# A change to a kernel

A Trainium2 kernel in Tile. Each change is traced through the code before it is run; then its result is given, and at the end why.

## The inputs

From the reference program:

~~~python
D_MODEL = 2048
BATCH = 1
SEQ = 256
DEPTH = 1
D_SSM = 1024
SSM_GROUP = 16
N_SSM_GROUPS = D_SSM // SSM_GROUP
SSM_STATE = 64
DT_MIN = 1e-3
DT_MAX = 1e-1
N_HEADS = 8
HEAD_DIM = 128
D_ATT = N_HEADS * HEAD_DIM
Q_BLOCK = 128
N_BRANCHES = 2
D_IN_PROJ = D_SSM + 3 * D_ATT + N_BRANCHES * D_MODEL
N_EXPERT_GROUPS = 4
EXPERTS_PER_GROUP = 8
N_EXPERTS = N_EXPERT_GROUPS * EXPERTS_PER_GROUP
TOP_K_IN_GROUP = 2
D_FF_EXPERT = 512
EPS = 1e-6
kernel_name = "hybrid_s5_stickbreaking_hmoe_block"
~~~

The reference program's inputs, by name, type and shape:

~~~text
x: float32 [1, 256, 2048]
attn_norm_g: float32 [1, 2048]
w_in: float32 [1, 2048, 8192]
lambda_re: float32 [1, 64, 64]
lambda_im: float32 [1, 64, 64]
log_dt: float32 [1, 64]
ssm_b_re: float32 [1, 64, 64, 16]
ssm_b_im: float32 [1, 64, 64, 16]
ssm_c_re: float32 [1, 64, 16, 64]
ssm_c_im: float32 [1, 64, 16, 64]
ssm_d: float32 [1, 1024]
w_glu: float32 [1, 1024, 1024]
q_norm_g: float32 [1, 128]
k_norm_g: float32 [1, 128]
w_branch_ssm: float32 [1, 1024, 2048]
w_branch_att: float32 [1, 1024, 2048]
w_out: float32 [1, 2048, 2048]
ffn_norm_g: float32 [1, 2048]
router_group_w: float32 [1, 2048, 4]
router_group_b: float32 [1, 4]
router_expert_w: float32 [1, 2048, 32]
router_expert_b: float32 [1, 32]
expert_w_gate: float32 [1, 32, 2048, 512]
expert_w_up: float32 [1, 32, 2048, 512]
expert_w_down: float32 [1, 32, 512, 2048]
~~~

## The kernel

This version passes the check below. Parts that the changes do not touch are left out, as marked.

~~~python
import math
from contextlib import ExitStack
import concourse.bass as bass
import concourse.tile as tile
from concourse import mybir
from concourse._compat import with_exitstack
from concourse.masks import make_identity
F32 = mybir.dt.float32
F32R = mybir.dt.float32r
I32 = mybir.dt.int32
AF = mybir.ActivationFunctionType
OP = mybir.AluOpType
AX = mybir.AxisListType
PSUM = bass.MemoryType.PSUM
P = 128
T = 256
D = 2048
EPS = 1e-6
NE = 32
CAP = 32
BIG = 1.0e4
NEG = -1.0e30
MAGIC = 12582912.0
class Meter:
    def __init__(self, eng, load, key):
        self.eng, self.load, self.key = eng, load, key
# ... lines 27 to 54 left out
def hybrid_block(ctx, tc, A, out):
    nc = tc.nc
    load = {"vec": 0.0, "act": 0.0, "pe": 0.0}
    vec = Meter(nc.vector, load, "vec")
# ... lines 59 to 61 left out
    U = [ctx.enter_context(tc.tile_pool(name=f"u{i}", bufs=1)) for i in range(10)]
    def unit(i, shape, dt, name):
        return U[i].tile(shape, dt, name=name, tag="u")
    def slot(h, shape, dt, name):
        return U[6].tile(shape, dt, name=name, tag=f"h{h}")
    cp = ctx.enter_context(tc.tile_pool(name="cp", bufs=1))
    wctx = ExitStack()
    wp = wctx.enter_context(tc.tile_pool(name="wp", bufs=3))
    pacc = ctx.enter_context(tc.tile_pool(name="pacc", bufs=4, space=PSUM))
    pbg = ctx.enter_context(tc.tile_pool(name="pbg", bufs=2, space=PSUM))
    ctx.enter_context(tc.manual_schedule())
    def acc_tile(name="acc"):
        return pacc.tile([P, 512], F32, name=name, tag="acc")
    def bg_tile(k):
        return pbg.tile([P, 512], F32, name="bg" + "ab"[k], tag="bg" + "ab"[k])
    blocks = []
    def add_block(src, nk, begin, mm, fin):
        blocks.append((src, nk, begin, mm, fin))
    subs = []
    raw_t, hl_t = {}, {}
    def dma(i):
        if i >= len(subs):
            return
        src, s = subs[i][:2]
        raw_t[i] = wp.tile([P, 2, 512], F32, name="raw", tag="raw")
        sp.dma_start(raw_t[i], src[:, 2 * s:2 * s + 2, :])
    def split(i):
        if i >= len(subs):
            return
        raw = raw_t.pop(i)
        h = wp.tile([P, 2, 512], F32R, name="wh", tag="wh")
        l = wp.tile([P, 2, 512], F32R, name="wl", tag="wl")
        act.copy(h, raw)
        vec.tensor_tensor(l, raw, h, op=OP.subtract)
        hl_t[i] = (h, l)
    xh = unit(0, [P, 16, T], F32R, "xh")
    xl = unit(1, [P, 16, T], F32R, "xl")
    xT = unit(4, [P, 16, T], F32, "xT")
    g1 = cp.tile([P, 16], F32, name="g1")
    small = cp.tile([P, 3, 32], F32, name="lamdt")
    dsk = cp.tile([P, 8], F32, name="dsk")
    qkg = cp.tile([P, 2], F32, name="qkg")
    g2 = cp.tile([P, 16], F32, name="g2")
    wrg = cp.tile([P, 16, 36], F32, name="wrg")
    rbias = cp.tile([P, 36], F32, name="rbias")
    ident = cp.tile([P, P], F32, name="ident")
    make_identity(nc, ident)
    ones = cp.tile([P, P], F32, name="ones")
    pool.memset(ones, 1.0)
    uge = cp.tile([P, P], F32, name="uge")
    pool.affine_select(out=uge, in_=ones, pattern=[[-1, P]], compare_op=OP.is_ge, fill=0.0,
                       base=0, channel_multiplier=1)
    ult = cp.tile([P, P], F32, name="ult")
    pool.affine_select(out=ult, in_=ones, pattern=[[1, P]], compare_op=OP.is_gt, fill=0.0,
                       base=0, channel_multiplier=-1)
    nmask = cp.tile([P, P], F32, name="nmask")
    pool.memset(nmask, 0.0)
    pool.affine_select(out=nmask, in_=nmask, pattern=[[1, P]], compare_op=OP.is_gt, fill=NEG,
                       base=0, channel_multiplier=-1)
    iota = cp.tile([P, 32], F32, name="iota")
    pool.iota(iota, pattern=[[1, 32]], base=0, channel_multiplier=0, allow_small_or_imprecise_dtypes=True)
    iotan = cp.tile([P, 32], F32, name="iotan")
    vec.tensor_scalar(iotan, iota, -BIG, None, op0=OP.add)
    desc = cp.tile([P, 8], F32, name="desc")
    vec.tensor_scalar(desc, iota[:, 0:8], -1.0, 8.0, op0=OP.mult, op1=OP.add)
    def rsqrt(y, v, t):
        act.activation(t, v, AF.Sqrt)
        vec.reciprocal(y, t)
        vec.tensor_tensor(t, y, y, op=OP.mult)
        vec.tensor_tensor(t, t, v, op=OP.mult)
        vec.tensor_scalar(t, t, -0.5, 1.5, op0=OP.mult, op1=OP.add)
        vec.tensor_tensor(y, y, t, op=OP.mult)
    rstd = cp.tile([P, 2], F32, name="rstd")
    rstdB = cp.tile([P, T], F32, name="rstdB")
    uy = unit(2, [P, 2, 8, T], F32, "uy")
    uT, yT = uy[:, 0], uy[:, 1]
    prog = {"step": 0}
    def b_orient(src, nk, lh, ll, fin, flag=None):
        st = {}
        def begin():
            if flag:
                need(flag)
            st["a"] = [acc_tile() for _ in range(2)]
        def mm(s, h, l):
            for kk in range(2):
                k = 2 * s + kk
                for t in range(2):
                    a = st["a"][t]
                    tt = slice(t * P, t * P + P)
                    pe.matmul(a, lh(k)[:, tt], h[:, kk], start=(k == 0), stop=False)
                    pe.matmul(a, lh(k)[:, tt], l[:, kk], start=False, stop=False)
                    pe.matmul(a, ll(k)[:, tt], h[:, kk], start=False, stop=(k == nk - 1))
        add_block(src, nk, begin, mm, lambda: fin(st["a"]))
    def a_orient(src, nk, rh, rl, fin, banks, flag=None):
        st = {}
        def begin():
            if flag:
                need(flag)
            st["a"] = banks()
        def mm(s, h, l):
            for kk in range(2):
                k = 2 * s + kk
                for m in range(4):
                    a = st["a"][m][:, 0:T]
                    mc = slice(m * P, m * P + P)
                    pe.matmul(a, h[:, kk, mc], rh(k), start=(k == 0), stop=False)
                    pe.matmul(a, h[:, kk, mc], rl(k), start=False, stop=False)
                    pe.matmul(a, l[:, kk, mc], rh(k), start=False, stop=(k == nk - 1))
        add_block(src, nk, begin, mm, lambda: fin(st["a"]))
    acc4 = lambda: [acc_tile() for _ in range(4)]
    bg4 = lambda: [bg_tile(0), bg_tile(0), bg_tile(1), bg_tile(1)]
    def u_fin(n):
        def f(a):
            for m in range(4):
                vec.tensor_tensor(uT[:, 4 * n + m, :], a[m][:, 0:T], rstdB, op=OP.mult)
            if n == 1:
                prog["u"] = True
        return f
    for n in range(2):
        a_orient(A["win"][n], 16, lambda k: xh[:, k], lambda k: xl[:, k], u_fin(n), bg4 if n == 0 else acc4)
    S = {}
    def qkv_fin(which, half):
        def f(a):
            if which == 0 and half == 0:
                S["vq"] = unit(9, [P, 4, 1024], F32, "vq")
                S["qk"] = unit(3, [P, 2, 2, 1024], F32, "qk")
            if which == 2 and half == 0:
                S["v"] = S["vq"][:, 0:2]
            for t in range(2):
                dst = (S["v"][:, t] if which == 2 else S["qk"][:, which, t])[:, 512 * half:512 * half + 512]
                act.activation(dst, a[t], AF.Copy, scale=rstd[:, t:t + 1])
            prog[("qkv", which, half)] = True
        return f
# ... lines 195 to 197 left out
    def gate_fin(which, n):
        def f(a):
            if n == 0:
                need("qkT" if which == 1 else "att")
                S["gate", which] = unit(3 if which == 1 else 4, [P, 2, D], F32, f"gate{which}")
            for t in range(2):
                act.activation(S["gate", which][:, t, 512 * n:512 * n + 512], a[t], AF.Sigmoid,
                               scale=rstd[:, t:t + 1])
        return f
    for n in range(4):
        b_orient(A["win"][12 + n], 16, lambda k: xh[:, k], lambda k: xl[:, k], gate_fin(1, n))
    YA = {}
    def att_fin(n):
        def f(a):
            c = slice(512 * n, 512 * n + 512)
            for t in range(2):
                g = S["gate", 1][:, t, c]
                vec.tensor_tensor(g, a[t], g, op=OP.mult)
        return f
# ... lines 217 to 220 left out
    def glu_fin(n):
        def f(a):
            if n == 0:
                ys = unit(7, [P, 2, 8, T], F32R, "ys")
                S["ys"] = (ys[:, 0], ys[:, 1])
            for m in range(4):
                b = 4 * n + m
                act.activation(uT[:, b], a[m][:, 0:T], AF.Sigmoid)
                vec.tensor_tensor(uT[:, b], uT[:, b], yT[:, b], op=OP.mult)
                act.copy(S["ys"][0][:, b], uT[:, b])
                vec.tensor_tensor(S["ys"][1][:, b], uT[:, b], S["ys"][0][:, b], op=OP.subtract)
        return f
# ... lines 233 to 235 left out
        def f(a):
            c = slice(512 * n, 512 * n + 512)
            if n == 0:
                S["mh"] = unit(0, [P, 16, T], F32R, "mh")
                S["ml"] = unit(1, [P, 16, T], F32R, "ml")
            for t in range(2):
                g = S["gate", 0][:, t, c]
                m = S["gate", 1][:, t, c]
                vec.tensor_tensor(g, a[t], g, op=OP.mult)
                vec.tensor_tensor(m, m, g, op=OP.add)
            for t in range(2):
                later(1, lambda t=t: merge_tr(n, t))
        return f
    def merge_tr(n, t):
        ps = bg_tile(t)
        for i in range(4):
            k = 4 * n + i
            pe.transpose(ps[:, P * i:P * i + P], S["gate", 1][:, t, P * k:P * k + P], ident)
        tt = slice(P * t, P * t + P)
        pv = ps.rearrange("p (i c) -> p i c", i=4)
        act.copy(S["mh"][:, 4 * n:4 * n + 4, tt], pv)
        vec.tensor_tensor(S["ml"][:, 4 * n:4 * n + 4, tt], pv, S["mh"][:, 4 * n:4 * n + 4, tt], op=OP.subtract)
    for n in range(4):
        b_orient(A["wbs"][n], 8, lambda k: S["ys"][0][:, k], lambda k: S["ys"][1][:, k], ssm_fin(n))
    ssq = cp.tile([P, 2, 4], F32, name="ssq")
    def out_fin(n):
        def f(a):
            c = slice(512 * n, 512 * n + 512)
            x2 = S["x2"]
            if n == 0:
                xt2 = unit(2, [P, 4, 4, T], F32, "xt2")
                S["xt2"] = [xt2[:, i] for i in range(4)]
                S["lg"] = [bg_tile(1), bg_tile(1)]
            for t in range(2):
                vec.tensor_tensor(x2[:, t, c], x2[:, t, c], a[t], op=OP.add)
            for t in range(2):
                later(1, lambda t=t: x2_tr(n, t))
            for t in range(2):
                later(2, lambda t=t: route_mm(n, t))
        return f
    def x2_tr(n, t):
        ps = bg_tile(0)
        for i in range(4):
            k = 4 * n + i
            pe.transpose(ps[:, P * i:P * i + P], S["x2"][:, t, P * k:P * k + P], ident)
        act.copy(S["xt2"][n][:, :, P * t:P * t + P], ps.rearrange("p (i c) -> p i c", i=4))
        junk = slot(n, [P, 512], F32, "junk")
        act.activation(junk, S["x2"][:, t, 512 * n:512 * n + 512], AF.Square, accum_out=ssq[:, t, n:n + 1])
    def route_mm(n, t):
        for i in range(4):
            k = 4 * n + i
            pe.matmul(S["lg"][t][:, 0:36], S["xt2"][n][:, i, P * t:P * t + P], wrg[:, k], start=(k == 0), stop=(k == 15))
    for n in range(4):
        b_orient(A["wout"][n], 16, lambda k: S["mh"][:, k], lambda k: S["ml"][:, k], out_fin(n))
    for bi, (src, nk, begin, mm, fin) in enumerate(blocks):
        for s in range(nk // 2):
            subs.append((src, s, nk, begin, mm, fin))
    def x_prep(c):
        ks = slice(4 * c, 4 * c + 4)
        for k in range(4 * c, 4 * c + 4):
            vec.tensor_scalar(xT[:, k], xT[:, k], g1[:, k:k + 1], None, op0=OP.mult)
        act.copy(xh[:, ks], xT[:, ks])
        vec.tensor_tensor(xl[:, ks], xT[:, ks], xh[:, ks], op=OP.subtract)
# ... lines 299 to 311 left out
    BC = unit(8, [P, 8, 32, 16], F32, "BC")
    xtok = unit(3, [P, 2, D], F32, "xtok")
    def side_loads():
        pool.dma_start(BC[:, 0:4], A["bc"])
        pool.dma_start(dsk, A["ssm_d"])
        pool.dma_start(qkg, A["qkg"])
        pool.dma_start(g2, A["g2"])
        pool.dma_start(wrg, A["wr"])
        pool.dma_start(rbias, A["rb"])
        prog["side"] = True
    rtmp = cp.tile([P, 3, 2], F32, name="rtmp")
    def init_stats():
        pool.dma_start(small, A["lamdt"])
        pool.dma_start(xtok[:, 0], A["x"][0])
        yield 0
        yield 0
        pool.dma_start(xtok[:, 1], A["x"][1])
        yield 0
        yield 0
        side_loads()
        yield 0
        for t in range(2):
            act.activation(xtok[:, t], xtok[:, t], AF.Square, accum_out=rtmp[:, 0, t:t + 1])
        vec.tensor_scalar(rtmp[:, 1], rtmp[:, 0], 1.0 / D, EPS, op0=OP.mult, op1=OP.add)
        rsqrt(rstd, rtmp[:, 1], rtmp[:, 2])
        yield 2.0
        ps = acc_tile()
        for t in range(2):
            pe.transpose(ps[:, P * t:P * t + P], rstd[:, t:t + 1].to_broadcast([P, P]), ident)
        vec.tensor_copy(rstdB, ps[:, 0:T])
        prog["rsb"] = True
        yield 0.5
        vec.tensor_tensor(wrg, wrg, g2[:, :, None].to_broadcast([P, 16, 36]), op=OP.mult)
        vec.tensor_scalar(qkg[:, 0:1], qkg[:, 0:1], float(P) ** -0.5, None, op0=OP.mult)
        yield 0.8
    coef = [cp.tile([P, 2, 2, 16], F32, name=f"coef{h}") for h in range(2)]
    prod = [cp.tile([P, 2, 2, 16], F32, name=f"prod{h}") for h in range(2)]
    def scan(Vs):
        at = [1, 1]
        while ("V", 0) not in prog:
            yield 0
        yield -1
        while min(at) < P:
            on = [h for h in range(2) if ("V", h) in prog and at[h] < P]
            for h in on:
                X, c = Vs[h], at[h]
                vec.tensor_tensor(prod[h], X[:, c - 1][:, :, None, :].to_broadcast([P, 2, 2, 16]), coef[h], op=OP.mult)
            for k in range(2):
                for h in on:
                    X, c = Vs[h], at[h]
                    vec.tensor_tensor(X[:, c], X[:, c], prod[h][:, k], op=OP.add)
            for h in on:
                at[h] += 1
            if len(on) == 1:
                load["vec"] += 0.4
            yield 1 if on else 0
        prog["scan"] = True
    def ssm():
        sm = unit(7, [P, 40, 32], F32, "sm")
        smi = cp.tile([P, 32], I32, name="smi")
        cnt = [0]
        def new():
            cnt[0] += 1
            return sm[:, cnt[0] - 1]
        def tt(o, a, b, op):
            vec.tensor_tensor(o, a, b, op=op)
            return o
        def mul(a, b, o=None):
            return tt(new() if o is None else o, a, b, OP.mult)
# ... lines 381 to 406 left out
        act.activation(sh, r, AF.Sin, scale=0.5)
# ... lines 408 to 423 left out
        vec.tensor_scalar(a2i, a2i, 2.0, None, op0=OP.mult)
# ... lines 425 to 431 left out
        def bc(a):
            return a[:, :, None].to_broadcast([P, 32, 16])
        bre, bim, t1, t2 = (BC[:, 4 + i] for i in range(4))
        BBD = unit(9, [P, 4, 32, 32], F32, "BBD")
        CBD = unit(5, [P, 4, 32, 32], F32, "CBD")
        pool.memset(BBD.rearrange("p a b c -> p (a b c)"), 0.0)
        pool.memset(CBD.rearrange("p a b c -> p (a b c)"), 0.0)
        def diag(X, s, g):
            return X[64 * g:64 * g + 64, s, :, 16 * g:16 * g + 16]
        def part(a, g):
            return a[64 * g:64 * g + 64]
        while "side" not in prog:
            yield 0
        Br, Bi, Cr, Ci = (BC[:, i] for i in range(4))
# ... lines 446 to 472 left out
        for g in range(2):
            vec.scalar_tensor_tensor(diag(CBD, 3, g), part(t1, g), -1.0, part(t2, g), op0=OP.mult, op1=OP.subtract)
        yield 2.4
        yield 0
        BT = unit(4, [P, 8, 4, P], F32, "BT")
        for b in range(8):
            ps = bg_tile(1)
            for s in range(4):
                pe.transpose(ps[:, P * s:P * s + P], BBD[:, s, 4 * b:4 * b + 4, :].rearrange("p a c -> p (a c)"), ident)
            act.copy(BT[:, b], ps.rearrange("p (s c) -> p s c", s=4))
            yield 0.7
        CB = cp.tile([P, 8, 32], F32, name="CB")
        ps = bg_tile(1)
        for b in range(8):
            for j in range(4):
                for s in range(2):
                    pe.matmul(ps[32 * j:32 * j + 32, 32 * b:32 * b + 32], BBD[:, s, 4 * b + j], CBD[:, s, 4 * b + j],
                              start=(s == 0), stop=(s == 1), tile_position=(0, 32 * j))
            if b % 4 == 3:
                yield 1.0
        act.copy(CB, ps[:, 0:T].rearrange("p (b c) -> p b c", b=8))
        while "u" not in prog:
            yield 0
        yield 0
        Vs = [unit(7 + h, [P, P, 2, 16], F32, f"Vs{h}") for h in range(2)]
        gens.append(scan(Vs))
        for b in range(8):
            tiles = [bg_tile(0), bg_tile(0), bg_tile(1), bg_tile(1)]
            for ri in range(2):
                for (s, par) in ((2 + ri, 0), (ri, 1)):
                    for j in range(4):
                        js = slice(32 * j, 32 * j + 32)
                        pe.matmul(tiles[j][:, P * ri:P * ri + P], BT[js, b, s], uT[js, b, par::2],
                                  start=(par == 0), stop=(par == 1), tile_position=(32 * j, 0))
            for j in range(4):
                src = tiles[j][:, 0:T].rearrange("p (r c) -> p c r", r=2)
                dst = Vs[b // 4][:, :, :, 4 * (b % 4) + j]
                act.copy(dst, src)
            if b % 4 == 3:
                prog["V", b // 4] = True
            yield 0
        while "scan" not in prog:
            yield 0
        yield 0
        for b in range(8):
            ps = bg_tile(0)
            X = Vs[b // 4]
            for par in (1, 0):
                for si in range(3 if par == 0 else 2):
                    for j in range(4):
                        js = slice(32 * j, 32 * j + 32)
                        i = 4 * (b % 4) + j
                        if par == 1:
                            pe.matmul(ps[js, P:2 * P], CBD[:, si, 4 * b + j], X[:, :, si, i],
                                      start=(si == 0), stop=(si == 1), tile_position=(0, 32 * j))
                        elif si == 0:
                            pe.matmul(ps[js, 0:P], CB[js, b], uT[js, b, 0::2], start=True, stop=False,
                                      tile_position=(32 * j, 32 * j))
                        else:
                            pe.matmul(ps[js, 1:P], CBD[:, 1 + si, 4 * b + j], X[:, 0:P - 1, si - 1, i],
                                      start=False, stop=(si == 2), tile_position=(0, 32 * j))
            pt = lambda a: a.rearrange("p (c t) -> p t c", t=2)
            vec.scalar_tensor_tensor(pt(yT[:, b]), pt(uT[:, b]), dsk[:, b:b + 1],
                                     ps[:, 0:T].rearrange("p (t c) -> p t c", t=2), op0=OP.mult, op1=OP.add)
            yield 0.4
        prog["y"] = True
        zz = unit(5, [P, 2, 8, T], F32R, "zz")
        S["z"] = (zz[:, 0], zz[:, 1])
        c0 = math.sqrt(2.0 / math.pi) * 0.044715
# ... lines 542 to 552 left out
    hst = cp.tile([P, 3, 2, 2, 8], F32, name="hst")
    def attention():
# ... lines 555 to 574 left out
        QT = [slot(h, [P, 2, T], F32, f"qkT{h}") for h in range(8)]
# ... lines 576 to 586 left out
        AT = unit(4, [P, 2, 2, 2, 3, P], F32, "AT")
        gens.insert(0, heads(QT, AT[:, 0], (0, 2)))
        gens.insert(1, heads(QT, AT[:, 1], (4, 6)))
    def heads(QT, at, firsts):
        while ("qkv", 2, 1) not in prog:
            yield 0
        if firsts[0]:
            yield -3
        v = S["v"]
        z, e = at[:, 0], at[:, 1]
        zf, ef = (a.rearrange("p i a b -> p i (a b)") for a in (z, e))
        for h0 in firsts:
            for i in range(2):
                h = h0 + i
                ps = bg_tile(1)
                pe.matmul(ps[:, 0:T], QT[h][:, 1, 0:P], QT[h][:, 0], start=True, stop=True)
                pe.matmul(ps[:, T:T + P], QT[h][:, 1, P:T], QT[h][:, 0, P:T], start=True, stop=True)
                act.copy(zf[:, i, P:T], ps[:, P:T])
                vec.tensor_tensor(z[:, i, 0:3:2], ps[:, 0:384].rearrange("p (a b) -> p a b", a=3)[:, 0:3:2],
                                  nmask[:, None, :].to_broadcast([P, 2, P]), op=OP.add)
                yield 0
            act.activation(ef, zf, AF.Abs)
            act.activation(ef, ef, AF.Exp, scale=-1.0)
            act.activation(ef, ef, AF.Ln, bias=1.0)
            yield -2
            vec.scalar_tensor_tensor(ef, zf, 0.0, ef, op0=OP.max, op1=OP.add)
            yield 0
            for i in range(2):
                ps = bg_tile(0)
                pe.matmul(ps[:, 0:T], uge, ef[:, i, 0:T], start=True, stop=False)
                pe.matmul(ps[:, P:T], ones, ef[:, i, T:384], start=False, stop=True)
                pe.matmul(ps[:, T:384], uge, ef[:, i, T:384], start=True, stop=True)
                vec.tensor_tensor(zf[:, i], zf[:, i], ps[:, 0:384], op=OP.subtract)
                yield 0
            act.activation(ef, zf, AF.Exp)
            yield -2
            ps = bg_tile(1)
            for i in range(2):
                vs = slice(P * (h0 + i), P * (h0 + i) + P)
                pe.matmul(ps[:, T * i:T * i + T], v[:, 0, vs], ef[:, i, 0:T], start=True, stop=False)
                pe.matmul(ps[:, T * i + P:T * i + T], v[:, 1, vs], ef[:, i, T:384], start=False, stop=True)
            for i in range(2):
                y = slot(h0 + i, [P, 2, T], F32R, f"ya{h0 + i}")
                act.copy(y[:, 0], ps[:, T * i:T * i + T])
                vec.tensor_tensor(y[:, 1], ps[:, T * i:T * i + T], y[:, 0], op=OP.subtract)
                YA[h0 + i] = (y[:, 0], y[:, 1])
            yield 0
        if len(YA) == 8:
            prog["att"] = True
    ring = [U[i] for i in (8, 5, 7, 4, 3, 1)]
    pieces = [(e, i) for e in range(NE) for i in range(6)]
    ptile = {}
    nextp = [0]
    def load_piece():
        n = nextp[0]
        if n >= len(pieces):
            return
        e, i = pieces[n]
        tl = ring[n % len(ring)].tile([P, 4, 1024], F32, name="ew", tag="u")
        if i < 4:
            sp.dma_start(tl, A["wgu"][e][:, 4 * i:4 * i + 4, :])
        else:
            sp.dma_start(tl, A["wd"][e][:, 4 * (i - 4):4 * (i - 4) + 4, :])
        ptile[e, i] = tl
        nextp[0] += 1
    gens = [init_stats(), attention(), ssm()]
    pend = []
    def later(d, f):
        pend.append((prog["step"] + d, f))
    def run_pend():
        k = 0
        while k < len(pend):
            if pend[k][0] <= prog["step"]:
                pend.pop(k)[1]()
            else:
                k += 1
    def need(flag):
        while flag not in prog:
            assert gens
            for g in list(gens):
                if next(g, None) is None:
                    gens.remove(g)
    SLACK = 2.0
# ... lines 670 to 673 left out
    for i in range(nsub):
        prog["step"] = i
        src, s, nk, begin, mm, fin = subs[i]
        if i == 7:
            need("rsb")
        if i in (1, 3, 5):
            x_prep((i + 1) // 2)
        split(i + 2)
# ... lines 682 to 711 left out
    wctx.close()
    rt = ctx.enter_context(tc.tile_pool(name="rt", bufs=1, reuse_waits="tile"))
    w2 = ctx.enter_context(tc.tile_pool(name="w2", bufs=1, reuse_waits="tile"))
    ring.append(w2)
    r2 = cp.tile([P, 4, 2], F32, name="r2")
    vec.tensor_reduce(r2[:, 0], ssq, axis=AX.X, op=OP.add)
    vec.tensor_scalar(r2[:, 1], r2[:, 0], 1.0 / D, EPS, op0=OP.mult, op1=OP.add)
    rsqrt(r2[:, 2], r2[:, 1], r2[:, 3])
    rs2 = r2[:, 2]
    lg = rt.tile([P, 2, 36], F32, name="lgs")
    for t in range(2):
        vec.scalar_tensor_tensor(lg[:, t], S["lg"][t][:, 0:36], rs2[:, t:t + 1], rbias, op0=OP.mult, op1=OP.add)
    R1 = rt.tile([P, 12, 2], F32, name="R1")
    R4 = rt.tile([P, 3, 2, 4], F32, name="R4")
    R8 = rt.tile([P, 6, 2, 8], F32, name="R8")
    R32 = rt.tile([P, 5, 2, 4, 8], F32, name="R32")
    def bcl(a, n):
        return a[:, :, None].to_broadcast([P, 2, n])
    def first_max(oh, x, m, tmp, one, n):
        vec.tensor_reduce(m, x, axis=AX.X, op=OP.max)
        vec.tensor_tensor(tmp, x, bcl(m, n), op=OP.is_equal)
        vec.tensor_tensor(tmp, tmp, desc[:, None, 8 - n:8].to_broadcast([P, 2, n]), op=OP.mult)
        vec.tensor_reduce(one, tmp, axis=AX.X, op=OP.max)
        vec.tensor_tensor(oh, tmp, bcl(one, n), op=OP.is_equal)
# ... lines 736 to 747 left out
    vec.scalar_tensor_tensor(el, oh1, NEG, el, op0=OP.mult, op1=OP.add)
# ... lines 749 to 753 left out
    M = R32[:, 1].rearrange("p t g e -> p t (g e)")
# ... lines 755 to 771 left out
    G = R32[:, 2].rearrange("p t g e -> p t (g e)")
# ... lines 773 to 776 left out
    vec.scalar_tensor_tensor(Go, rank, float(CAP), G, op0=OP.is_ge, op1=OP.mult)
    OV = rt.tile([P, 3, 32], F32, name="OV")
# ... lines 779 to 785 left out
    ovn = rt.tile([P, 1], F32, name="ovn")
    vec.tensor_copy(ovn, OV[:, 1, 31:32])
    vec.tensor_tensor(OV[:, 1], OV[:, 1], OV[:, 0], op=OP.mult)
    OL = rt.tile([1, 32, 32], F32, name="OL")
    one_row = lambda a: a[0:1, None, :].to_broadcast([1, 32, 32])
    io1 = rt.tile([1, 32], F32, name="io1")
    vec.tensor_scalar(io1, iota[0:1], 1.0, None, op0=OP.add)
    vec.tensor_tensor(OL, one_row(OV[:, 1]), io1[:, :, None].to_broadcast([1, 32, 32]), op=OP.is_equal)
    vec.tensor_tensor(OL, OL, one_row(iota), op=OP.mult)
    olf = rt.tile([1, 33], F32, name="olf")
    vec.tensor_reduce(olf[:, 1:33], OL, axis=AX.X, op=OP.add)
    vec.tensor_copy(olf[:, 0:1], ovn[0:1])
    oli = rt.tile([1, 33], I32, name="oli")
    vec.tensor_copy(oli, olf)
    accv = unit(0, [P, 2, D], F32, "accv")
    XB = unit(2, [P, 2, 16, P], F32, "XB")
    XE = [None, None]
    SC = [None, None]
    def gather(q):
        EQ = slot(0, [P, 2, 4, 32], F32, "EQ")
        SL = slot(1, [P, 2, P], F32, "SL")
        es = slice(4 * q, 4 * q + 4)
        vec.tensor_tensor(EQ, slotv[:, :, es][:, :, :, None].to_broadcast([P, 2, 4, 32]),
                          iotan[:, None, None, :].to_broadcast([P, 2, 4, 32]), op=OP.is_equal)
        EQf = EQ.rearrange("p t e c -> p t (e c)")
        for t in range(2):
            vec.tensor_scalar(SL[:, t], EQf[:, t], rs2[:, t:t + 1], None, op0=OP.mult)
        vec.tensor_tensor(EQ, EQ, G[:, :, es][:, :, :, None].to_broadcast([P, 2, 4, 32]), op=OP.mult)
        X = XB[:, q % 2]
        for k4 in range(4):
            ps = bg_tile(0)
            for i in range(4):
                k = 4 * k4 + i
                for t in range(2):
                    pe.matmul(ps[:, P * i:P * i + P], x2[:, t, P * k:P * k + P], SL[:, t], start=(t == 0), stop=(t == 1))
            vec.tensor_tensor(X[:, 4 * k4:4 * k4 + 4], ps.rearrange("p (i c) -> p i c", i=4),
                              g2[:, 4 * k4:4 * k4 + 4, None].to_broadcast([P, 4, P]), op=OP.mult)
        ps = bg_tile(1)
        for t in range(2):
            pe.transpose(ps[:, P * t:P * t + P], EQf[:, t], ident)
        sc = slot(2 + q % 2, [P, T], F32, "sc")
        act.copy(sc, ps[:, 0:T])
        XE[q % 2], SC[q % 2] = X, sc
    Y4 = [None]
    def expert(e):
        q, i = divmod(e, 4)
        X = XE[q % 2]
        gu = acc_tile()
        for k in range(16):
            w = ptile[e, k // 4]
            for j in range(4):
                pe.matmul(gu[32 * j:32 * j + 32, 0:T], X[:, k, 32 * i:32 * i + 32], w[:, k % 4, T * j:T * j + T],
                          start=(k == 0), stop=(k == 15), tile_position=(0, 32 * j))
            if k % 4 == 3:
                load_piece()
        sg = slot(4 + e % 2, [P, P], F32, "sg")
        act.activation(sg, gu[:, 0:P], AF.Silu)
        vec.tensor_tensor(sg, sg, gu[:, P:T], op=OP.mult)
        ht = bg_tile(1)
        pe.transpose(ht[:, 0:P], sg, ident)
        hT = slot(6 + e % 2, [P, P], F32, "hT")
        act.copy(hT, ht[:, 0:P])
        dn = acc_tile()
        for j in range(4):
            w = ptile[e, 4 + j // 2].rearrange("p a b -> p (a b)").rearrange("p (j c) -> p j c", j=2)
            for c in range(4):
                pe.matmul(dn[32 * c:32 * c + 32, :], hT[:, 32 * j:32 * j + 32], w[:, j % 2, 512 * c:512 * c + 512],
                          start=(j == 0), stop=(j == 3), tile_position=(0, 32 * c))
            if j % 2 == 1:
                load_piece()
        if i == 0:
            Y4[0] = rt.tile([P, D], F32, name="Y4")
        for c in range(4):
            dst, srcp = Y4[0][32 * i:32 * i + 32, 512 * c:512 * c + 512], dn[32 * c:32 * c + 32, :]
            if c % 2:
                vec.tensor_copy(dst, srcp)
            else:
                act.copy(dst, srcp)
    def scatter(q):
        for t in range(2):
            for n in range(4):
                ps = acc_tile()
                pe.matmul(ps, SC[q % 2][:, P * t:P * t + P], Y4[0][:, 512 * n:512 * n + 512], start=True, stop=True)
                c = slice(512 * n, 512 * n + 512)
                vec.tensor_tensor(accv[:, t, c], (x2 if q == 0 else accv)[:, t, c], ps, op=OP.add)
    while nextp[0] < len(ring):
        load_piece()
    gather(0)
    for e in range(NE):
        expert(e)
        if e % 4 == 2 and e < NE - 4:
            gather(e // 4 + 1)
        if e % 4 == 3:
            scatter(e // 4)
    XO = unit(3, [P, 16, T], F32, "XO")
    WO = [unit(u, [P, 4, 1024], F32, f"WO{u}") for u in (4, 5, 7, 2)]
# ... lines 882 to 887 left out
        for k4 in range(4):
# ... lines 889 to 926 left out
def _layout(inputs):
    import numpy as np
    g = {k: np.asarray(v) for k, v in inputs.items()}
    c = np.ascontiguousarray
    def tiles(w):
        k, n = w.shape
        return c(w.reshape(k // P, P, n // 512, 512).transpose(2, 1, 0, 3))
    def pair(a):
        return a.reshape(32, 2, 64, -1).transpose(1, 2, 0, 3).reshape(P, 32, -1)
    x = g["x"].reshape(T, D)
    out = {
# ... lines 938 to 940 left out
        "win": tiles(g["w_in"][0]),
        "lamdt": c(np.stack([pair(g["lambda_re"][0])[..., 0], pair(g["lambda_im"][0])[..., 0],
                             pair(np.repeat(g["log_dt"][0][:, None], 64, 1))[..., 0]], 1)),
        "bc": c(np.stack([pair(g["ssm_b_re"][0]), pair(g["ssm_b_im"][0]),
                          pair(g["ssm_c_re"][0].transpose(0, 2, 1)), pair(g["ssm_c_im"][0].transpose(0, 2, 1))], 1)),
        "ssm_d": c(g["ssm_d"].reshape(8, P).T),
        "qkg": c(np.stack([g["q_norm_g"][0], g["k_norm_g"][0]], 1)),
        "wglu": tiles(g["w_glu"][0]),
        "wbs": tiles(g["w_branch_ssm"][0]),
        "wba": tiles(g["w_branch_att"][0]),
        "wout": tiles(g["w_out"][0]),
# ... lines 952 to 959 left out
def kernel(**inputs):
    import concourse.bacc as _bacc
    import concourse.tile as _tile
    from concourse.bass_utils import run_bass_kernel_spmd as _run
    arrays = _layout(inputs)
    nc = _bacc.Bacc("TRN2", target_bir_lowering=False, num_devices=1)
    aps = {n: nc.dram_tensor(n, a.shape, mybir.dt.from_np(a.dtype), kind="ExternalInput").ap() for n, a in arrays.items()}
    out = nc.dram_tensor("out", (2, P, D), F32, kind="ExternalOutput").ap()
    with _tile.TileContext(nc) as tc:
        hybrid_block(tc, aps, out)
    r = _run(nc, [arrays], core_ids=[0])
    return r.results[0]["out"].reshape(1, T, D)
~~~

## The check

Each version is built for the chip and then run in the instruction-level simulator with its race detector on. The run must end, and the outputs must be finite and agree with the reference within bounds. A version can fail by a data race, a semaphore race, a deadlock, NaN or inf, wrong values, a read of memory that it has not written, or a refusal by the build. The simulator fills memory that was never written with NaN and refuses most reads of bytes that still belong to an earlier tile. Tile gives a tile its slot at its first write; tiles of one tag take their slots in the order in which the code first writes them, while other ready work may be reordered; a deadlock over slots is found when the kernel is built. The race detector takes semaphore waits and drains, with what follows from them, as order. Queue order serves between TensorE's matmuls and transposes, except in the row-tile case below; on another engine it does not order a compute instruction's write after an earlier compute instruction's read, whatever the distance. It also counts as data races, when nothing orders them, two engines on one PSUM bank and 32-partition quadrant, reads included; two matmuls from different row tiles of one tiling mode into one bank and quadrant; and two Pool instructions in which different Q7 cores both read or both write the same 16 partitions, the cores being counted from each operand's start partition. A wait on an engine's compute instruction covers its earlier compute instructions. Most reads of SBUF or PSUM bytes last written under another tensor's name are refused, padding included.

## Change 1, to the kernel above

~~~diff
--- before.py
+++ after.py
@@ -99,7 +99,7 @@
     xT = unit(4, [P, 16, T], F32, "xT")
     g1 = cp.tile([P, 16], F32, name="g1")
     small = cp.tile([P, 3, 32], F32, name="lamdt")
-    dsk = cp.tile([P, 8], F32, name="dsk")
+    dsk = cp.tile([P, 16], F32, name="dsk")
     qkg = cp.tile([P, 2], F32, name="qkg")
     g2 = cp.tile([P, 16], F32, name="g2")
     wrg = cp.tile([P, 16, 36], F32, name="wrg")
@@ -118,6 +118,19 @@
     pool.memset(nmask, 0.0)
     pool.affine_select(out=nmask, in_=nmask, pattern=[[1, P]], compare_op=OP.is_gt, fill=NEG,
                        base=0, channel_multiplier=-1)
+    perm = []
+    for i in range(2):
+        pt_ = slot(2 * i, [P, 2, P], F32, f"perm{i}")
+        pool.memset(pt_, 0.0)
+        for t in range(2):
+            pool.affine_select(out=pt_[:, t], in_=pt_[:, t], pattern=[[-2, P]], compare_op=OP.not_equal, fill=1.0,
+                               base=P * i - t, channel_multiplier=1)
+        perm.append(pt_)
+    dmask = cp.tile([P, 32], F32, name="dmask")
+    pool.memset(dmask, 0.0)
+    for i in range(4):
+        pool.affine_select(out=dmask, in_=dmask, pattern=[[-1, 32]], compare_op=OP.not_equal, fill=1.0,
+                           base=-32 * i, channel_multiplier=1)
     iota = cp.tile([P, 32], F32, name="iota")
     pool.iota(iota, pattern=[[1, 32]], base=0, channel_multiplier=0, allow_small_or_imprecise_dtypes=True)
     iotan = cp.tile([P, 32], F32, name="iotan")
@@ -132,11 +145,13 @@
         vec.tensor_scalar(t, t, -0.5, 1.5, op0=OP.mult, op1=OP.add)
         vec.tensor_tensor(y, y, t, op=OP.mult)
     rstd = cp.tile([P, 2], F32, name="rstd")
-    rstdB = cp.tile([P, T], F32, name="rstdB")
+    rstdp = cp.tile([P, 2], F32, name="rstdp")
     uy = unit(2, [P, 2, 8, T], F32, "uy")
-    uT, yT = uy[:, 0], uy[:, 1]
+    uS, yT = uy[:, 0].rearrange("p a (b c) -> p (a b) c", b=2), uy[:, 1]
+    uT = uy[:, 0]
+    uP = yT.rearrange("p (g a) (b t h) -> p (g a b) t h", g=4, a=2, b=4, t=2)
     prog = {"step": 0}
-    def b_orient(src, nk, lh, ll, fin, flag=None):
+    def b_orient(src, nk, lh, ll, fin, flag=None, par=False):
         st = {}
         def begin():
             if flag:
@@ -147,7 +162,7 @@
                 k = 2 * s + kk
                 for t in range(2):
                     a = st["a"][t]
-                    tt = slice(t * P, t * P + P)
+                    tt = slice(t, T, 2) if par else slice(t * P, t * P + P)
                     pe.matmul(a, lh(k)[:, tt], h[:, kk], start=(k == 0), stop=False)
                     pe.matmul(a, lh(k)[:, tt], l[:, kk], start=False, stop=False)
                     pe.matmul(a, ll(k)[:, tt], h[:, kk], start=False, stop=(k == nk - 1))
@@ -169,16 +184,25 @@
                     pe.matmul(a, l[:, kk, mc], rh(k), start=False, stop=(k == nk - 1))
         add_block(src, nk, begin, mm, lambda: fin(st["a"]))
     acc4 = lambda: [acc_tile() for _ in range(4)]
-    bg4 = lambda: [bg_tile(0), bg_tile(0), bg_tile(1), bg_tile(1)]
     def u_fin(n):
         def f(a):
-            for m in range(4):
-                vec.tensor_tensor(uT[:, 4 * n + m, :], a[m][:, 0:T], rstdB, op=OP.mult)
-            if n == 1:
-                prog["u"] = True
+            need("rstd")
+            for t in range(2):
+                act.activation(uP[:, 16 * n:16 * n + 16, t], a[t].rearrange("p (g h) -> p g h", h=32), AF.Copy,
+                               scale=rstdp[:, t:t + 1])
+            for c in range(2):
+                later(1 + c, lambda c=c: u_tr(2 * n + c))
         return f
+    def u_tr(c):
+        ps = bg_tile(c % 2)
+        for i in range(4):
+            b = 4 * c + i
+            pe.transpose(ps[:, P * i:P * i + P], uP[:, 2 * b:2 * b + 2].rearrange("p g t h -> p (g t h)"), ident)
+        vec.tensor_copy(uS[:, 4 * c:4 * c + 4], ps.rearrange("p (i c) -> p i c", i=4))
+        if c == 3:
+            prog["u"] = True
     for n in range(2):
-        a_orient(A["win"][n], 16, lambda k: xh[:, k], lambda k: xl[:, k], u_fin(n), bg4 if n == 0 else acc4)
+        b_orient(A["win"][n], 16, lambda k: xh[:, k], lambda k: xl[:, k], u_fin(n), par=True)
     S = {}
     def qkv_fin(which, half):
         def f(a):
@@ -322,25 +346,24 @@
     rtmp = cp.tile([P, 3, 2], F32, name="rtmp")
     def init_stats():
         pool.dma_start(small, A["lamdt"])
+        yield -3
         pool.dma_start(xtok[:, 0], A["x"][0])
-        yield 0
         yield 0
         pool.dma_start(xtok[:, 1], A["x"][1])
         yield 0
-        yield 0
         side_loads()
-        yield 0
+        yield -1
         for t in range(2):
             act.activation(xtok[:, t], xtok[:, t], AF.Square, accum_out=rtmp[:, 0, t:t + 1])
         vec.tensor_scalar(rtmp[:, 1], rtmp[:, 0], 1.0 / D, EPS, op0=OP.mult, op1=OP.add)
         rsqrt(rstd, rtmp[:, 1], rtmp[:, 2])
-        yield 2.0
-        ps = acc_tile()
         for t in range(2):
-            pe.transpose(ps[:, P * t:P * t + P], rstd[:, t:t + 1].to_broadcast([P, P]), ident)
-        vec.tensor_copy(rstdB, ps[:, 0:T])
-        prog["rsb"] = True
-        yield 0.5
+            ps = bg_tile(t)
+            for i in range(2):
+                pe.matmul(ps[:, 0:1], perm[i][:, t], rstd[:, i:i + 1], start=(i == 0), stop=(i == 1))
+            vec.tensor_copy(rstdp[:, t:t + 1], ps[:, 0:1])
+        prog["rstd"] = True
+        yield 0
         vec.tensor_tensor(wrg, wrg, g2[:, :, None].to_broadcast([P, 16, 36]), op=OP.mult)
         vec.tensor_scalar(qkg[:, 0:1], qkg[:, 0:1], float(P) ** -0.5, None, op0=OP.mult)
         yield 0.8
@@ -432,11 +455,13 @@
         def bc(a):
             return a[:, :, None].to_broadcast([P, 32, 16])
         bre, bim, t1, t2 = (BC[:, 4 + i] for i in range(4))
-        BBD = unit(9, [P, 4, 32, 32], F32, "BBD")
+        BBD = unit(9, [P, 2, 32, 2, 32], F32, "BBD")
         CBD = unit(5, [P, 4, 32, 32], F32, "CBD")
-        pool.memset(BBD.rearrange("p a b c -> p (a b c)"), 0.0)
+        pool.memset(BBD.rearrange("p a b t c -> p (a b t c)"), 0.0)
         pool.memset(CBD.rearrange("p a b c -> p (a b c)"), 0.0)
         def diag(X, s, g):
+            if X is BBD:
+                return X[64 * g:64 * g + 64, s % 2, :, 1 - s // 2, 16 * g:16 * g + 16]
             return X[64 * g:64 * g + 64, s, :, 16 * g:16 * g + 16]
         def part(a, g):
             return a[64 * g:64 * g + 64]
@@ -474,40 +499,46 @@
             vec.scalar_tensor_tensor(diag(CBD, 3, g), part(t1, g), -1.0, part(t2, g), op0=OP.mult, op1=OP.subtract)
         yield 2.4
         yield 0
-        BT = unit(4, [P, 8, 4, P], F32, "BT")
-        for b in range(8):
+        BT = unit(4, [P, 16, 2, P], F32, "BT")
+        for b in range(0, 16, 2):
             ps = bg_tile(1)
-            for s in range(4):
-                pe.transpose(ps[:, P * s:P * s + P], BBD[:, s, 4 * b:4 * b + 4, :].rearrange("p a c -> p (a c)"), ident)
-            act.copy(BT[:, b], ps.rearrange("p (s c) -> p s c", s=4))
+            for i in range(2):
+                for s in range(2):
+                    pe.transpose(ps[:, T * i + P * s:T * i + P * s + P],
+                                 BBD[:, s, 2 * (b + i):2 * (b + i) + 2].rearrange("p a t c -> p (a t c)"), ident)
+            act.copy(BT[:, b:b + 2], ps.rearrange("p (i s c) -> p i s c", i=2, s=2))
             yield 0.7
-        CB = cp.tile([P, 8, 32], F32, name="CB")
+        CB = cp.tile([P, 16, 32], F32, name="CB")
+        vec.tensor_tensor(CB, dmask[:, None, :].to_broadcast([P, 16, 32]), dsk[:, :, None].to_broadcast([P, 16, 32]),
+                          op=OP.mult)
         ps = bg_tile(1)
-        for b in range(8):
-            for j in range(4):
+        for b in range(16):
+            for i in range(2):
                 for s in range(2):
-                    pe.matmul(ps[32 * j:32 * j + 32, 32 * b:32 * b + 32], BBD[:, s, 4 * b + j], CBD[:, s, 4 * b + j],
-                              start=(s == 0), stop=(s == 1), tile_position=(0, 32 * j))
-            if b % 4 == 3:
+                    pe.matmul(ps[64 * i:64 * i + 32, 32 * b:32 * b + 32], BBD[:, s, 2 * b + i, 1], CBD[:, s, 2 * b + i],
+                              start=(s == 0), stop=(s == 1), tile_position=(0, 64 * i))
+            if b % 8 == 7:
                 yield 1.0
-        act.copy(CB, ps[:, 0:T].rearrange("p (b c) -> p b c", b=8))
+        for i in range(2):
+            r = slice(64 * i, 64 * i + 32)
+            vec.tensor_tensor(CB[r], CB[r], ps[r].rearrange("p (b c) -> p b c", b=16), op=OP.add)
         while "u" not in prog:
             yield 0
         yield 0
         Vs = [unit(7 + h, [P, P, 2, 16], F32, f"Vs{h}") for h in range(2)]
         gens.append(scan(Vs))
         for b in range(8):
-            tiles = [bg_tile(0), bg_tile(0), bg_tile(1), bg_tile(1)]
+            tiles = [bg_tile(0), bg_tile(1)]
             for ri in range(2):
-                for (s, par) in ((2 + ri, 0), (ri, 1)):
-                    for j in range(4):
-                        js = slice(32 * j, 32 * j + 32)
-                        pe.matmul(tiles[j][:, P * ri:P * ri + P], BT[js, b, s], uT[js, b, par::2],
-                                  start=(par == 0), stop=(par == 1), tile_position=(32 * j, 0))
-            for j in range(4):
-                src = tiles[j][:, 0:T].rearrange("p (r c) -> p c r", r=2)
-                dst = Vs[b // 4][:, :, :, 4 * (b % 4) + j]
-                act.copy(dst, src)
+                for i in range(2):
+                    r = slice(64 * i, 64 * i + 64)
+                    for a in range(2):
+                        pe.matmul(tiles[i][:, T * a + P * ri:T * a + P * ri + P], BT[r, 2 * b + a, ri], uS[r, 2 * b + a],
+                                  start=True, stop=True, tile_position=(64 * i, 0))
+            for i in range(2):
+                src = tiles[i].rearrange("p (a r c) -> p c r a", a=2, r=2)
+                j = 4 * (b % 4) + i
+                act.copy(Vs[b // 4][:, :, :, j:j + 3:2], src)
             if b % 4 == 3:
                 prog["V", b // 4] = True
             yield 0
@@ -515,25 +546,25 @@
             yield 0
         yield 0
         for b in range(8):
-            ps = bg_tile(0)
+            pp = [bg_tile(0), bg_tile(0)]
             X = Vs[b // 4]
             for par in (1, 0):
-                for si in range(3 if par == 0 else 2):
+                ps = pp[par]
+                for si in range(3):
                     for j in range(4):
                         js = slice(32 * j, 32 * j + 32)
                         i = 4 * (b % 4) + j
-                        if par == 1:
-                            pe.matmul(ps[js, P:2 * P], CBD[:, si, 4 * b + j], X[:, :, si, i],
-                                      start=(si == 0), stop=(si == 1), tile_position=(0, 32 * j))
-                        elif si == 0:
-                            pe.matmul(ps[js, 0:P], CB[js, b], uT[js, b, 0::2], start=True, stop=False,
-                                      tile_position=(32 * j, 32 * j))
+                        r = 64 * (j % 2) + 32 * par
+                        if si == 0:
+                            pe.matmul(ps[js, 0:P], CB[r:r + 32, 2 * b + j // 2],
+                                      uS[r:r + 32, 2 * b + j // 2], start=True, stop=False, tile_position=(r, 32 * j))
+                        elif par == 1:
+                            pe.matmul(ps[js, 0:P], CBD[:, si - 1, 4 * b + j], X[:, :, si - 1, i],
+                                      start=False, stop=(si == 2), tile_position=(0, 32 * j))
                         else:
                             pe.matmul(ps[js, 1:P], CBD[:, 1 + si, 4 * b + j], X[:, 0:P - 1, si - 1, i],
                                       start=False, stop=(si == 2), tile_position=(0, 32 * j))
-            pt = lambda a: a.rearrange("p (c t) -> p t c", t=2)
-            vec.scalar_tensor_tensor(pt(yT[:, b]), pt(uT[:, b]), dsk[:, b:b + 1],
-                                     ps[:, 0:T].rearrange("p (t c) -> p t c", t=2), op0=OP.mult, op1=OP.add)
+                act.copy(yT[:, b, par::2], ps[:, 0:P])
             yield 0.4
         prog["y"] = True
         zz = unit(5, [P, 2, 8, T], F32R, "zz")
@@ -588,11 +619,8 @@
         gens.insert(0, heads(QT, AT[:, 0], (0, 2)))
         gens.insert(1, heads(QT, AT[:, 1], (4, 6)))
     def heads(QT, at, firsts):
-        while ("qkv", 2, 1) not in prog:
-            yield 0
         if firsts[0]:
             yield -3
-        v = S["v"]
         z, e = at[:, 0], at[:, 1]
         zf, ef = (a.rearrange("p i a b -> p i (a b)") for a in (z, e))
         for h0 in firsts:
@@ -620,6 +648,9 @@
                 yield 0
             act.activation(ef, zf, AF.Exp)
             yield -2
+            while ("qkv", 2, 1) not in prog:
+                yield 0
+            v = S["v"]
             ps = bg_tile(1)
             for i in range(2):
                 vs = slice(P * (h0 + i), P * (h0 + i) + P)
@@ -674,8 +705,6 @@
     for i in range(nsub):
         prog["step"] = i
         src, s, nk, begin, mm, fin = subs[i]
-        if i == 7:
-            need("rsb")
         if i in (1, 3, 5):
             x_prep((i + 1) // 2)
         split(i + 2)
@@ -712,7 +741,9 @@
     wctx.close()
     rt = ctx.enter_context(tc.tile_pool(name="rt", bufs=1, reuse_waits="tile"))
     w2 = ctx.enter_context(tc.tile_pool(name="w2", bufs=1, reuse_waits="tile"))
+    w3 = ctx.enter_context(tc.tile_pool(name="w3", bufs=1, reuse_waits="tile"))
     ring.append(w2)
+    ring.append(w3)
     r2 = cp.tile([P, 4, 2], F32, name="r2")
     vec.tensor_reduce(r2[:, 0], ssq, axis=AX.X, op=OP.add)
     vec.tensor_scalar(r2[:, 1], r2[:, 0], 1.0 / D, EPS, op0=OP.mult, op1=OP.add)
@@ -786,7 +817,10 @@
     ovn = rt.tile([P, 1], F32, name="ovn")
     vec.tensor_copy(ovn, OV[:, 1, 31:32])
     vec.tensor_tensor(OV[:, 1], OV[:, 1], OV[:, 0], op=OP.mult)
-    OL = rt.tile([1, 32, 32], F32, name="OL")
+    XY = unit(2, [P, 2, 16, P], F32, "XY")
+    XB = XY[:, 0]
+    Y4 = XY[:, 1].rearrange("p a b -> p (a b)")
+    OL = Y4[0:1, 0:1024].rearrange("p (a b) -> p a b", a=32)
     one_row = lambda a: a[0:1, None, :].to_broadcast([1, 32, 32])
     io1 = rt.tile([1, 32], F32, name="io1")
     vec.tensor_scalar(io1, iota[0:1], 1.0, None, op0=OP.add)
@@ -798,8 +832,6 @@
     oli = rt.tile([1, 33], I32, name="oli")
     vec.tensor_copy(oli, olf)
     accv = unit(0, [P, 2, D], F32, "accv")
-    XB = unit(2, [P, 2, 16, P], F32, "XB")
-    XE = [None, None]
     SC = [None, None]
     def gather(q):
         EQ = slot(0, [P, 2, 4, 32], F32, "EQ")
@@ -811,33 +843,37 @@
         for t in range(2):
             vec.tensor_scalar(SL[:, t], EQf[:, t], rs2[:, t:t + 1], None, op0=OP.mult)
         vec.tensor_tensor(EQ, EQ, G[:, :, es][:, :, :, None].to_broadcast([P, 2, 4, 32]), op=OP.mult)
-        X = XB[:, q % 2]
         for k4 in range(4):
             ps = bg_tile(0)
             for i in range(4):
                 k = 4 * k4 + i
                 for t in range(2):
                     pe.matmul(ps[:, P * i:P * i + P], x2[:, t, P * k:P * k + P], SL[:, t], start=(t == 0), stop=(t == 1))
-            vec.tensor_tensor(X[:, 4 * k4:4 * k4 + 4], ps.rearrange("p (i c) -> p i c", i=4),
+            vec.tensor_tensor(XB[:, 4 * k4:4 * k4 + 4], ps.rearrange("p (i c) -> p i c", i=4),
                               g2[:, 4 * k4:4 * k4 + 4, None].to_broadcast([P, 4, P]), op=OP.mult)
+            yield
         ps = bg_tile(1)
         for t in range(2):
             pe.transpose(ps[:, P * t:P * t + P], EQf[:, t], ident)
         sc = slot(2 + q % 2, [P, T], F32, "sc")
         act.copy(sc, ps[:, 0:T])
-        XE[q % 2], SC[q % 2] = X, sc
-    Y4 = [None]
-    def expert(e):
+        SC[q % 2] = sc
+    def expert(e, gen):
         q, i = divmod(e, 4)
-        X = XE[q % 2]
         gu = acc_tile()
-        for k in range(16):
-            w = ptile[e, k // 4]
-            for j in range(4):
-                pe.matmul(gu[32 * j:32 * j + 32, 0:T], X[:, k, 32 * i:32 * i + 32], w[:, k % 4, T * j:T * j + T],
-                          start=(k == 0), stop=(k == 15), tile_position=(0, 32 * j))
-            if k % 4 == 3:
-                load_piece()
+        for k4 in range(4):
+            next(gen, None)
+            if k4 == 0:
+                next(gen, None)
+            w = ptile[e, k4]
+            for kk in range(4):
+                k = 4 * k4 + kk
+                for j in range(4):
+                    pe.matmul(gu[32 * j:32 * j + 32, 0:T], XB[:, k, 32 * i:32 * i + 32], w[:, kk, T * j:T * j + T],
+                              start=(k == 0), stop=(k == 15), tile_position=(0, 32 * j))
+            load_piece()
+        for _ in gen:
+            pass
         sg = slot(4 + e % 2, [P, P], F32, "sg")
         act.activation(sg, gu[:, 0:P], AF.Silu)
         vec.tensor_tensor(sg, sg, gu[:, P:T], op=OP.mult)
@@ -853,10 +889,8 @@
                           start=(j == 0), stop=(j == 3), tile_position=(0, 32 * c))
             if j % 2 == 1:
                 load_piece()
-        if i == 0:
-            Y4[0] = rt.tile([P, D], F32, name="Y4")
         for c in range(4):
-            dst, srcp = Y4[0][32 * i:32 * i + 32, 512 * c:512 * c + 512], dn[32 * c:32 * c + 32, :]
+            dst, srcp = Y4[32 * i:32 * i + 32, 512 * c:512 * c + 512], dn[32 * c:32 * c + 32, :]
             if c % 2:
                 vec.tensor_copy(dst, srcp)
             else:
@@ -865,16 +899,13 @@
         for t in range(2):
             for n in range(4):
                 ps = acc_tile()
-                pe.matmul(ps, SC[q % 2][:, P * t:P * t + P], Y4[0][:, 512 * n:512 * n + 512], start=True, stop=True)
+                pe.matmul(ps, SC[q % 2][:, P * t:P * t + P], Y4[:, 512 * n:512 * n + 512], start=True, stop=True)
                 c = slice(512 * n, 512 * n + 512)
                 vec.tensor_tensor(accv[:, t, c], (x2 if q == 0 else accv)[:, t, c], ps, op=OP.add)
     while nextp[0] < len(ring):
         load_piece()
-    gather(0)
     for e in range(NE):
-        expert(e)
-        if e % 4 == 2 and e < NE - 4:
-            gather(e // 4 + 1)
+        expert(e, gather(e // 4) if e % 4 == 0 else iter(()))
         if e % 4 == 3:
             scatter(e // 4)
     XO = unit(3, [P, 16, T], F32, "XO")
@@ -943,7 +974,7 @@
                              pair(np.repeat(g["log_dt"][0][:, None], 64, 1))[..., 0]], 1)),
         "bc": c(np.stack([pair(g["ssm_b_re"][0]), pair(g["ssm_b_im"][0]),
                           pair(g["ssm_c_re"][0].transpose(0, 2, 1)), pair(g["ssm_c_im"][0].transpose(0, 2, 1))], 1)),
-        "ssm_d": c(g["ssm_d"].reshape(8, P).T),
+        "ssm_d": c(np.repeat(g["ssm_d"].reshape(16, 2, 1, 32), 2, 2).reshape(16, P).T),
         "qkg": c(np.stack([g["q_norm_g"][0], g["k_norm_g"][0]], 1)),
         "wglu": tiles(g["w_glu"][0]),
         "wbs": tiles(g["w_branch_ssm"][0]),
~~~

### Trace

1. Diff, in order.
   - `dsk` grows to [P,16].
   - `perm` tiles go in pool U[6], tags h0 and h2. `dmask` [P,32] is new in `cp`.
   - `rstdB` goes and `rstdp` [P,2] comes. `uS`, `uT` and `uP` are views of `uy` (U[2]).
   - `b_orient` gets `par`. The u projection becomes token-major, with transposes `u_tr` through bga/bgb. `bg4` is removed.
   - `init_stats` has other yields, and N=1 matmuls into bga/bgb.
   - `BBD`, `BT` and `CB` are laid out again. The Vs matmuls use 64-row tiles, and the y stage uses two bga banks.
   - `heads` waits for v later. Flag "rsb" is gone.
   - Pool `w3` joins the ring. `OL`, `XB` and `Y4` are views of `XY` (U[2]). `gather` is a generator. The `ssm_d` layout changes.

2. `perm`: the value is `128i - t + p - 2m`. `not_equal` keeps 0 where it is nonzero and fills 1 where 128i+p = 2m+t. The matmul with `rstd[:, i:i+1]` over i=0,1 therefore gives `rstdp[m,t] = rstd(token 2m+t)`. Each t has its own bank, start at i=0 and stop at i=1. Do tags h0 and h2 collide with `QT`? `QT` needs the qkv blocks, which follow `u_fin`'s `need("rstd")`, so perm's last read is earlier in code. Closed.

3. `need("rstd")` inside `u_fin(0)`: can it spin? `init_stats` has no loop on a flag before `prog["rstd"] = True`, so it ends. `qkv_fin` and `gate_fin` read `rstd` after that, which covers the removed "rsb".

4. u projection. `slice(t, T, 2)` for t=1 covers tokens 1,3,..,255, 128 columns, so row m of `a[t]` is token 2m+t, scaled by `rstdp[m,t]`.
   - `uP` merges g, a, b at strides 512, 256, 64, which is uniform, giving [P,32,2,32]. For n=1 the groups are 16..31.
   - `u_tr(c)`: c=0 takes b=0..3, c=3 takes b=12..15. `uP[:, 2b:2b+2]` is 128 contiguous values in order (g,t,h). So `uS[64a+32t+h, b, m]` is channel 32(2b+a)+h at token 2m+t.
   - n=0 supplies groups 0..15, which c=0,1 read. n=1 supplies the rest for c=2,3.
   - "u" is set at c=3, queued last. `uP` lies in yT's half under the same tile, and yT is written only after "scan". Closed.

5. `BBD`. `diag` sends s to `[s % 2, :, 1 - s // 2]`: s=ri goes to t=1 and s=2+ri to t=0. The old code paired 2+ri with par 0 and ri with par 1, so this agrees with uS's t. `BT[:, b, s]` has partitions (a,t,c), the same order as uS. The memset spans 2·32·2·32 = 4096 elements, all of it.

6. Vs stage. Does one bank get two row tiles? `tiles[i]` takes only `tile_position=(64 * i, 0)`. tiles[0] is tag bga and tiles[1] is bgb, so each bank sees one row tile. Columns are T·a+P·ri = 0, 256, 128, 384, all with start and stop. The Trainium skill says `first_mm` clears bits, not data, so finished neighbours survive. The block is 2(2b+a)+i = 4b+2a+i, and the destination `j:j+3:2` with j=4(b%4)+i gives a=0,1 at j and j+2. For b=7, i=1 these are 13 and 15. Closed.

7. `CB`. Every byte is first written by dmask·dsk. `_layout` is partly left out, but the changed line is shown: reshape (16,2,1,32) repeated on axis 2 gives p=(a,t,c), so dsk[p,bb] is D of channel 32(2bb+a)+c. dmask is 1 at p%32 = c.
   - The product groups write rows 64i..64i+31, columns 32b..32b+31; b=15 ends at 512, one bank. Each pair s=0,1 completes before the next group clears bits.
   - Rows 64i+32.. keep only D, and the read `ps[r]` touches written quadrants only. `dsk` arrives under "side", for which ssm waited.

8. y stage. r = 64(j%2)+32·par.
   - par=0 uses rows with CB plus D against even tokens. par=1 uses D alone against odd tokens, then `CBD[:, 0:2]` on X unshifted. par=0 uses CBD 2 and 3 on X shifted by one. This matches the old sum with the skip folded in.
   - Row tiles: in bank pp[par], quadrant j has one 32-row tile, then full-height tiles, a different tiling mode. The next b may swap slots, but the slot is taken after the ACT read, which itself waited for PE. No collision found.
   - pp[1] is written first and both bga slots are used; ACT reads pp[1] while PE writes the other bank. `yT[:, b, par::2]` receives 128 columns twice, 256 in all.

9. `heads`. The wait on ("qkv",2,1) now sits after the second Exp, before `ps = bg_tile(1)`, so no bank is held there. `v` is read after it. AT shares U[4] with BT, and heads may now write AT earlier. The lines of `attention` that gate this are left out. BT's last read is eight turns after "u", set near step 18, whereas heads need q and k of all heads. The same applies to the pace of `init_stats` against vq taking U[9] from BBD. Printed lines show no inversion, but this remains uncertain.

10. The ring has 8 slots and 8 pieces are loaded first. After piece m is consumed, piece m+8 goes into the same slot: m=0 gives 8, after k4=0 of expert 0. The last loads stop at 192. Expert e has 8+6e pieces on entry and needs 6e+6. No read is too early.

11. `gather` as a generator. k4=0 calls next twice, so chunks 0,1 are ready; k4=1 gives chunk 2; k4=2 gives chunk 3; k4=3 finishes and sets `SC`. Each XB chunk is written before it is read. For e=4 the chunk overwrite follows experts 0..3 in code and is tracked inside `XY`. The gu groups stay open in an acc bank while gather uses bg banks, so no bits are cleared. `scatter` reads Y4 after all four 32-row parts are written.

12. `XY` first writes `OL` in Y4's row 0. `xt2` was last read by `route_mm`, before `lg`. Y4 is later rewritten under the same tile. `WO` takes U[2] after scatter(7) in code. Closed.

13. Space. U is 10·16384 = 163840. Printed `cp` tiles, with rounding, come to about 9792. Against about 208 KiB that leaves about 39,200. Early, wp takes 36864 and fits. Late, w2+w3 = 32768 leaves about 6,400 for rt. Printed rt tiles come to about 3000, and OL (4096) and Y4 (8192) left rt. Some lines are left out, so an unseen `rt` tile cannot be excluded; those known are of 256 or 384 bytes.

14. Weighing: no printed line gives a fault. The riskiest new access is the y stage's 32-row matmul into pp[par], closed by `r = 64 * (j % 2) + 32 * par`, one row tile per quadrant and bank. What remains is space for rt, if an unseen line adds a tile, and unseen generator timing for U[4] and U[9]. The forecast is a pass.

Verdict before the run: it passes the check (chance of passing: 76 in 100).

### Result

The version passed the check.

## Why change 1 passed

A near version failed with a data race:

~~~text
PsumBankConflict: PSUM bank conflict (core 0): PE WRITE(bga_3113) and the earlier PE WRITE(bga_3113) both use PSUM bank 5, partitions 0-31, and nothing orders them: the earlier instruction is PE instruction #1261 and engine PE is only synchronized with PE instructions through #1217. PSUM collision: two Tensor Engine matmuls from different row tiles (stationary operands at SBUF partitions 32 and 0, tiling mode 32x32) write the same PSUM bank quadrant (partitions 0-31 and 0-31) without ordering. The PE array runs different row tiles of one tiling mode concurrently; on trn2 this is NRT error 1004 (PSUM_COLLISION) at 4 or more fp32 columns per matmul and silently wrong sums at 1-2 columns.
[cut]
~~~

From that version to this one:

~~~diff
--- before.py
+++ after.py
@@ -547,7 +547,8 @@
         yield 0
         for b in range(8):
-            ps = bg_tile(0)
+            pp = [bg_tile(0), bg_tile(0)]
             X = Vs[b // 4]
             for par in (1, 0):
+                ps = pp[par]
                 for si in range(3):
                     for j in range(4):
@@ -556,13 +557,13 @@
                         r = 64 * (j % 2) + 32 * par
                         if si == 0:
-                            pe.matmul(ps[js, P * par:P * par + P], CB[r:r + 32, 2 * b + j // 2],
+                            pe.matmul(ps[js, 0:P], CB[r:r + 32, 2 * b + j // 2],
                                       uS[r:r + 32, 2 * b + j // 2], start=True, stop=False, tile_position=(r, 32 * j))
                         elif par == 1:
-                            pe.matmul(ps[js, P:2 * P], CBD[:, si - 1, 4 * b + j], X[:, :, si - 1, i],
+                            pe.matmul(ps[js, 0:P], CBD[:, si - 1, 4 * b + j], X[:, :, si - 1, i],
                                       start=False, stop=(si == 2), tile_position=(0, 32 * j))
                         else:
                             pe.matmul(ps[js, 1:P], CBD[:, 1 + si, 4 * b + j], X[:, 0:P - 1, si - 1, i],
                                       start=False, stop=(si == 2), tile_position=(0, 32 * j))
-            act.copy(yT[:, b].rearrange("p (c t) -> p t c", t=2), ps[:, 0:T].rearrange("p (t c) -> p t c", t=2))
+                act.copy(yT[:, b, par::2], ps[:, 0:P])
             yield 0.4
         prog["y"] = True
~~~

The easiest place to break is the y stage, where 32-row products must reach one output quadrant from two row positions: `r = 64 * (j % 2) + 32 * par`. For j=0 that is row tile 32 at par=1 and row tile 0 at par=0, both written to partitions 0-31.

The near version kept one `ps = bg_tile(0)` for both passes and separated them only by columns, `P * par`. Its message fits exactly that: bga_3113, partitions 0-31, row tiles 32 and 0, mode 32x32. Quadrant 0 means j=0; which b it was is not printed. The full-height matmuls between the two did not order them for the checker.

Here `pp = [bg_tile(0), bg_tile(0)]` with `ps = pp[par]` leaves each bank and quadrant one 32-row tile. Before a slot is reused, `act.copy(yT[:, b, par::2], ps[:, 0:P])` must have read it, which orders PE against its older writes.

The earlier kernel used one bank safely because its only 32-row product per quadrant was at `(32 * j, 32 * j)`.

The rule comes from the message and the PSUM page's measurement. The vendor guide quoted there forbids different row tiles in one bank at once, without the quadrant. This version still writes from rows 32 and 96 into different quadrants of pp[1]; chip behaviour there is not run.

The trace in hindsight. The forecast was right, for the real reason: step 8 decided it, by finding one 32-row tile per bank and quadrant and slot reuse behind the ACT read.

Step 13 is false in "those known are of 256 or 384 bytes": the printed `rt` tiles run from 4 bytes (`ovn`) to 1280 (`R32`), and none is 256. Its other sums recount correctly: 9792 for `cp`, about 39,200 left, about 6,400 after the two ring pools, about 3000 printed in `rt`.

Step 9 (U[4] and U[9] timing) rested on left-out lines, and step 13 left its space total open. The pass settles both for this build: it fits, and no slot deadlock or race was found.

To carry over. When a change makes small-row matmuls reach one output quadrant from different row positions, list the row tile for each bank and quadrant: separate columns, or full-height matmuls issued between them, did not satisfy the checker, while a separate PSUM tile per row position did.
